# A change to a kernel

A Trainium2 kernel in raw Bass. Each change is traced through the code before it is run; then its result is given, and at the end why.

## The inputs

From the reference program:

~~~python
D_MODEL = 1024
BATCH = 1
SEQ = 256
DEPTH = 2
EPS = 1e-5
HEAD_DIM = 64
SSD_HEADS = 8
SSD_WIDTH = SSD_HEADS * HEAD_DIM
SSD_GROUPS = 2
SSD_STATE = 128
SSD_CHUNK = 128
CONV_K = 4
XBC_WIDTH = SSD_WIDTH + 2 * SSD_GROUPS * SSD_STATE
MOBA_HEADS = 4
MOBA_WIDTH = MOBA_HEADS * HEAD_DIM
MOBA_BLOCK = 256
MOBA_TOPK = 3
MOBA_QBLOCK = 64
SWA_HEADS = 4
SWA_KV_HEADS = 2
SWA_WIDTH = SWA_HEADS * HEAD_DIM
SWA_KV_WIDTH = SWA_KV_HEADS * HEAD_DIM
SWA_WINDOW = 128
SWA_BLOCK = 128
MIX_WIDTH = SSD_WIDTH + MOBA_WIDTH + SWA_WIDTH
N_IN = SSD_WIDTH + XBC_WIDTH + SSD_HEADS + 3 * MOBA_WIDTH + SWA_WIDTH + 2 * SWA_KV_WIDTH
PEER_HEADS = 8
PEER_TOPK = 16
PEER_NKEYS = 128
PEER_EXPERTS = PEER_NKEYS * PEER_NKEYS
PEER_DKEY = 256
PEER_HALF = PEER_DKEY // 2
PEER_CHUNK = 128
NSA_HEADS = 8
NSA_HEAD_DIM = 64
NSA_KV_HEADS = 2
NSA_GROUP = NSA_HEADS // NSA_KV_HEADS
NSA_WIDTH = NSA_HEADS * NSA_HEAD_DIM
KV_WIDTH = NSA_KV_HEADS * NSA_HEAD_DIM
CMP_LEN = 32
CMP_STRIDE = 16
def setup_inputs(seed=0):
    out = dict(first_inputs(seed))
    for name, value in second_inputs(seed + 1).items():
        if name != "x":
            out[name + "_2"] = value
    return out
def setup_inputs(seed=0):
    import zlib
    import numpy as np
    out = dict(_drawn_inputs(seed))
    spreads = {}
    factors = {'norm2_g': 2.884,
     'conv_b': 4.935,
     'ssd_norm_g': 3.953,
     'moba_norm_g': 4.514,
     'swa_sinks': 3.444,
     'swa_norm_g': 4.372,
     'ffn1_pre_g_2': 2.911,
     'ffn1_post_g_2': 3.714,
     'nsa_out_g_2': 3.427,
     'ret_gn_g_2': 6.096,
     'mix_post_g_2': 3.098,
     'xa_pre_g_2': 3.483,
     'xa_post_g_2': 3.343,
     'ffn2_pre_g_2': 5.3,
     'ffn2_post_g_2': 7.359}
    for name, (base, spread) in spreads.items():
        noise = np.random.default_rng([zlib.crc32(name.encode()), seed]).standard_normal(out[name].shape)
        drawn = base * np.exp(spread * noise) if base else spread * noise
        out[name] = __import__('jax').numpy.asarray(drawn.astype(out[name].dtype))
    for name, factor in factors.items():
        out[name] = (out[name] * factor).astype(out[name].dtype)
    return out
~~~

## The kernel

This version passes the check below. Parts that the changes do not touch are left out, as marked.

~~~python
from contextlib import ExitStack
import concourse.bass as bass
import numpy as np
from concourse import mybir
F32 = mybir.dt.float32
F32R = mybir.dt.float32r
BF16 = mybir.dt.bfloat16
U32 = mybir.dt.uint32
ALU = mybir.AluOpType
ACT = mybir.ActivationFunctionType
AX = mybir.AxisListType
P = 128
DEPTH = 2
D = 1024
T = 256
TT = T // P
KC = D // P
NBLK = 512
TILE = KC * NBLK
RING = 4
ADA_DVE = 6
PART = TILE // 2
NEG = -1e30
LOWEST = -3.0e38
HD = 64
# ... lines 26 to 39 left out
D_FF = 2816
FC = D_FF // P
NSA_H, NSA_G = 8, 2
NCMP = (T - 32) // 16 + 1
JP = 16
# ... lines 45 to 62 left out
        self.next = 0
        self.fills = {}
        self.tiles = {}
        self.parts = {}
        self.last_part = {}
    def fill(self, name, n, bank=None, times=1, parts=0, of=None, last=None, start=0):
        for i in range(start, start + n):
            b = self.next if bank is None else bank + i
            if bank is None:
                self.next = (b + 1) % 8
            self.fills[name, i] = (b, self.count[b], self.fill_count[b])
            self.count[b] += times
            if last:
                self.last_part[name, i] = name, last[i]
            elif parts:
                self.last_part[name, i] = of or name, i if parts == 1 else i // 2 * parts + parts - 1
            else:
                self.fill_count[b] += times
# ... lines 81 to 86 left out
def plan_first(before=None):
# ... lines 88 to 138 left out
def plan_second(before):
    p = Plan([c + b for c, b in zip(before.count, before.bank_base)], 0)
    p.fill_base = [c + b for c, b in zip(before.fill_count, before.fill_base)]
    for f in ("f1", "f2"):
        if f == "f2":
# ... lines 144 to 166 left out
            p.fill("oT", 4)
            p.fill("nout", 4, last=(2, 2, 3, 3))
            p.fill("xk", 4, parts=1)
            p.fill("xv", 4, parts=2)
            p.fill("xT", 4)
            p.fill("xq", 4, parts=1)
            p.fill("xS", XH)
            p.fill("xPT", XH)
            p.fill("xO", XH)
# ... lines 176 to 183 stand in the diff
    assert len(p.parts) % 4 == 0
    return p
# ... lines 186 to 197 left out
class At:
    def __init__(self, plan, l, banks_filled, banks_emptied, tiles_landed, tiles_used, ps, ring, part):
        self.plan, self.l, self.part = plan, l, part
        self.bf, self.be, self.tl, self.tu = banks_filled, banks_emptied, tiles_landed, tiles_used
        self.ps, self.ring = ps, ring
    def bank(self, name, i=0):
        return self.ps[:, self.plan.fills[name, i][0], :]
# ... lines 205 to 207 left out
    def free(self, name, i=0, it=0):
        b, n = self._use(name, i, it)
        return self.be[b], n + 1
    def filled(self, name, i=0, it=0):
        if (name, i) in self.plan.last_part:
            return self.part(self.plan, self.l, *self.plan.last_part[name, i]).done()
        b, _, n = self.plan.fills[name, i]
        return self.bf[b], self.l * self.plan.fill_count[b] + it + (self.plan.fill_base[b] + n + 1)
    def emptied(self, name, i=0, it=0):
        b, n = self._use(name, i, it)
        return self.be[b], n + 2
    def fill_sem(self, name, i=0):
        return self.bf[self.plan.fills[name, i][0]]
    def empty_sem(self, name, i=0):
        return self.be[self.plan.fills[name, i][0]]
# ... lines 223 to 241 left out
class Part:
# ... lines 243 to 251 left out
        return self.sems["upper_used"], self._count(0)
    def upper_copied(self):
        return self.sems["lower_ready"], self._count(RAW - SPLIT)
    def upper(self):
        return self.sems["upper_ready"], self._count(0)
    def lower_free(self):
        return self.sems["parts_done"], self._count(0)
    def lower(self):
        return self.sems["lower_ready"], self._count(RAW)
    def done(self):
        return self.sems["parts_done"], self._count(SPLIT)
# ... lines 263 to 268 left out
def two_mixers_and_peer_then_nsa_retention_memory(nc, a, out, gates_dram, mem_dram, ada_dram):
# ... lines 270 to 273 left out
    with ctx:
# ... lines 275 to 280 left out
        work_at = -(-nc.sbuf_base // 32) * 32
        work = sb("work", 16384)
        scr_at = -(-nc.sbuf_base // 32) * 32
        scr = sb("scr", 6144)
# ... lines 285 to 290 left out
        hT_at = -(-nc.sbuf_base // 32) * 32
# ... lines 292 to 303 left out
        upper_ready, upper_used = sem("upper_ready"), sem("upper_used")
        lower_ready, parts_done = sem("lower_ready"), sem("parts_done")
# ... lines 306 to 312 left out
        def S(name):
            if name not in signals:
                signals[name] = sem(name)
            return signals[name]
        def expert_part(l, it, n):
            return Part(it + (firsts[l].turn_base + firsts[l].turns - TURNS), n, piece_sems)
        def part(plan, l, name, i, after=0):
            return Part(l * plan.turns + plan.turn_base, plan.parts[name, i] + after, piece_sems)
# ... lines 321 to 330 left out
        def view(buf, at_, n, pat=None, **kw):
            v = buf[:, at_:at_ + n]
            return v.rearrange(pat, **kw) if pat else v
# ... lines 334 to 375 left out
        ada_row = [scr[0:1, c:c + NBLK // 2] for c in (512, 5888)]
        def ada_sub(s):
            return view(work, 14336 + NBLK * (s % 4), NBLK)
        gates_in = view(scr, 768, 4096, "p (b g i t) -> p b g i t", b=2, g=16, i=8)
        gact = [view(b, at_ + 1024 * j, 1024, "p (u c t) -> p u c t", u=2, c=2)
                for b, at_, n in ((mod, 2048, 3), (rowp, 0, 3), (work, 0, 14)) for j in range(n)]
        def parts_at(name, shape, at_):
            return nc.alloc_sbuf_tensor_at(name, shape, F32R, offset=at_)
        raw = ring[:, 0:2, :].rearrange("p s (r n) -> p (s r) n", r=2)
        upper = parts_at("weights_upper", [P, 2, PART], ring_at + 4 * 2 * TILE)
        lower = parts_at("weights_lower", [P, 2, PART], ring_at + 4 * 3 * TILE)
        hT_up = parts_at("hT_upper", [P, KC, T], hT_at)
# ... lines 388 to 394 stand in the diff
               parts_at("positions_lower", [P, 2, JP, 30], work_at + 4 * 8688))
# ... lines 396 to 401 stand in the diff
        qr = view(work, 3072, 1024, "p (c t) -> p c t", c=4)
        kr = view(work, 4096, 1024, "p (c t) -> p c t", c=4)
        vr = view(work, 5120, 1024, "p (a n) -> p a n", a=TT)
# ... lines 405 to 407 left out
        sel = [view(b, at_ + 384 * j, 384) for b, at_, n in
               ((work, 10800, 3), (work, 1024, 2), (scr, 3072, 2), (work, 14336, 1)) for j in range(n)]
        ro = view(work, 3072, 1024, "p (a n) -> p a n", a=TT)
        Zsum = view(scr, 2048, 960, "p (s j n) -> p s j n", s=2, j=JP)
        retm = view(work, 14832, RH * 384, "p (h n) -> p h n", h=RH)
        memnT = view(scr, 0, 2048, "p (c t) -> p c t", c=KC)
# ... lines 414 to 452 left out
                sp.sem_inc(S("held"), 1)
# ... lines 454 to 456 left out
            sp.sem_inc(S("held"), 1)
# ... lines 458 to 520 left out
        def _(g):
# ... lines 522 to 532 left out
            for l in range(DEPTH):
                g.wait_ge(*part(firsts[l], 0, "wq", 7).lower())
                for n in range(2 * CHOOSE + SPLIT):
                    p_ = expert_part(l, 0, n)
# ... lines 537 to 541 left out
        def _(pe):
            mm = nc.tensor.matmul
# ... lines 544 to 552 left out
                    pe.sem_inc(S("held"), 1)
# ... lines 554 to 562 left out
            def scaled_transposes(k, name, value, busy=0):
                if busy:
                    keep_busy(k, name, busy)
                for t in range(TT):
                    pe.wait_ge(S("diag"), value + (t + 1))
                    pe.sem_inc(S("held"), 1)
                    for i in range(4):
                        if t == 0:
                            pe.wait_ge(*k.free(name, i))
                        for e in range(2):
                            c = 2 * i + e
                            m = mm(k.bank(name, i)[:, (2 * e + t) * P:(2 * e + t + 1) * P],
                                   x[:, t, c * P:(c + 1) * P], diag[:, t, :], start=True, stop=True,
                                   skip_group_check=True)
                        if t == TT - 1:
                            m.then_inc(k.fill_sem(name, i), 1)
            def wait_for_half(fresh, half, c):
                k, name, signal, value, *turned = fresh
                if half == 0:
                    pe.wait_ge(S(signal), value + ((c // 2 + 2) % 4 if turned else c // 2) + 1)
                else:
                    pe.wait_ge(*k.emptied(name, c // 2))
            def halves_of(p_, c):
                return (w[:, p_.r % SPLIT, :].rearrange("p (c n) -> p c n", c=c) for w in (upper, lower))
            def by_feature(p_, bank, src, fresh=None):
                up, lo = halves_of(p_, KC)
                pe.wait_ge(*p_.upper())
                for e in range(2):
                    for n in range(2):
                        for c in range(KC):
                            if fresh and e == 0 and c % 2 == 0:
                                wait_for_half(fresh, n, c)
                            s_ = src[n] if fresh else src[1 - n]
                            m = mm(bank[:, e * T:(e + 1) * T], up[:, c, e * P:(e + 1) * P], s_[:, c, :],
                                   start=(e == 0 and n == 0 and c == 0), stop=False, skip_group_check=True)
                m.then_inc(upper_used, 1)
                pe.wait_ge(*p_.lower())
                for e in range(2):
                    for c in range(KC):
                        m = mm(bank[:, e * T:(e + 1) * T], lo[:, c, e * P:(e + 1) * P], src[0][:, c, :],
                               start=False, stop=(c == KC - 1), skip_group_check=True)
                m.then_inc(parts_done, 1)
# ... lines 605 to 610 stand in the diff
                    pe.wait_ge(*k.free(name, fill + t))
                for i in range(first_tile, tiles):
                    p_ = part(k.plan, l, name, tile + i)
                    up, lo = halves_of(p_, 4)
                    mine = range(4 * i, min(4 * i + 4, chunks))
                    pe.wait_ge(*p_.upper())
                    for t in range(TT):
                        for n in range(2):
# ... lines 619 to 626 stand in the diff
                                       skip_group_check=True)
                    m.then_inc(upper_used, 1)
                    pe.wait_ge(*p_.lower())
                    for t in range(TT):
                        for c in mine:
                            m = mm(k.bank(name, fill + t)[:, 0:cols], src[0][:, c, t * P:(t + 1) * P],
                                   lo[:, c - 4 * i, 0:cols], start=False, stop=(c == chunks - 1),
                                   skip_group_check=True)
                    m.then_inc(parts_done, 1)
            def half_by_token(k, l, name, i, src=hT2, fresh=None):
                nb, later = i % 2, i // 2
                first_c = KC // 2 * (1 - later)
                p_ = part(k.plan, l, name, i)
                up, lo = halves_of(p_, 4)
                for t in range(TT if not later else 0):
                    pe.wait_ge(*k.free(name, 2 * nb + t))
                pe.wait_ge(*p_.upper())
                for t in range(TT):
                    for n in range(2):
                        for c in range(4):
                            if fresh and nb == 0 and t == 0 and c % 2 == 0:
                                wait_for_half(fresh, n, first_c + c)
# ... lines 649 to 651 left out
                m.then_inc(upper_used, 1)
                pe.wait_ge(*p_.lower())
# ... lines 654 to 657 left out
                m.then_inc(parts_done, 1)
# ... lines 659 to 675 left out
            for l in range(DEPTH):
# ... lines 677 to 686 left out
                        pe.sem_inc(S("held"), 1)
# ... lines 688 to 775 left out
                for i in range(4):
                    if i % 2 == 0:
                        signal, banks = ("att_out", (2, 3)) if i == 0 else ("ssd_out", (0, 1))
# ... lines 779 to 797 left out
                def ada_rows(n):
                    for tile in range(ADA_TILES if l + 1 < DEPTH else 0):
                        if ada_sub_step(KC * tile + KC - 1) + 2 == n:
                            pe.wait_ge(*k.free("row", 0, tile))
                            pe.wait_ge(S("ada_used"), KC * tile + KC)
                            mm(k.bank("row")[0:1, :], ones[:, 0:1], ada_acc[tile % 2], start=True, stop=True,
                               skip_group_check=True).then_inc(k.fill_sem("row"), 1)
# ... lines 805 to 827 left out
                for i in range(4):
                    pe.wait_ge(*k.free("acc", i))
                    mm(k.bank("acc", i), zeros, cst[:, 0:NBLK], start=True, stop=False, skip_group_check=True)
                def second_layer(n, t, u):
                    p_ = expert_part(l, 0, n)
                    up, lo = halves_of(p_, 2)
                    def one_pass(src, w):
                        for c in range(2):
                            for t_ in range(TT):
                                for dh in range(2):
                                    m = mm(k.bank("acc", 2 * t_ + dh), src[:, u, c, t_ * P:(t_ + 1) * P],
                                           w[:, c, dh * NBLK:(dh + 1) * NBLK], start=False, stop=False,
                                           skip_group_check=True)
                        return m
                    pe.wait_ge(*p_.upper())
                    pe.wait_ge(S("gated"), l * (2 * TURNS) + t * 2 + (u + 1))
                    one_pass(hid_lo, up)
                    one_pass(hid_up, up).then_inc(upper_used, 1)
                    pe.wait_ge(*p_.lower())
                    one_pass(hid_up, lo).then_inc(parts_done, 1)
# ... lines 848 to 851 left out
                for i in range(4):
                    mm(k.bank("acc", i)[:, 0:2], zeros, cst[:, 0:2], start=False, stop=True,
                       skip_group_check=True).then_inc(k.fill_sem("acc", i), 1)
            with pe.Fori(0, DEPTH) as l:
                k = at(second, l)
# ... lines 857 to 866 stand in the diff
                    parts_by_feature(k, l, "nin", i, fresh=(k, "nT", "upper_gain", (l * 4 + 1) * 4))
                def all_scores(name, c0):
                    for i in range(NSA_H):
# ... lines 870 to 875 left out
                def all_values(name, turned, src, c0):
                    pe.wait_ge(*k.free(name, 0))
                    pe.wait_ge(*k.free(name, 1))
                    for i in range(NSA_H):
                        pe.wait_ge(*k.emptied(turned, i))
# ... lines 881 to 885 left out
                pe.wait_ge(*k.emptied("nin", 5))
# ... lines 887 to 891 left out
                for i in range(4):
                    pe.wait_ge(*k.emptied("ret", i))
                for i in range(RH):
                    pe.wait_ge(*k.free("rS", i))
# ... lines 896 to 913 left out
                for i in range(4):
                    s = i // 2
                    p_ = part(second, l, "cw1", i)
                    up, lo = halves_of(p_, JP // 2)
                    def one_pass(z, w, start=False, stop=False):
                        for j in range(JP // 2):
                            m = mm(k.bank("hid")[0:30, s * T:(s + 1) * T], z[:, s, JP // 2 * (i % 2) + j, :],
                                   w[:, j, :], start=(start and j == 0), stop=(stop and j == JP // 2 - 1),
                                   skip_group_check=True)
# ... lines 923 to 933 left out
                pe.sem_inc(S("held"), 1)
# ... lines 935 to 974 left out
                for t in range(TT):
                    pe.wait_ge(*k.free("cO", t))
                    for g_ in range(2):
                        m = mm(k.bank("cO", t)[:, g_ * T:(g_ + 1) * T], cPT[:, (2 * t + g_) * P:(2 * t + g_ + 1) * P],
                               vcbd[:, g_, :, :].rearrange("p r d -> p (r d)"), start=True, stop=True,
                               skip_group_check=True)
                    m.then_inc(k.fill_sem("cO", t), 1)
                for i in range(4):
                    if i % 2 == 0:
                        signal, banks = ("ret_out", (2, 3)) if i == 0 else ("nsa_out", (0, 1))
# ... lines 985 to 1012 left out
                for i in range(XH):
                    pe.wait_ge(*k.emptied("xPT", i))
                    pe.wait_ge(*k.free("xO", i))
                    for e in range(2):
                        for c in range(2):
                            v0 = i * 2 * P + e * P
                            m = mm(k.bank("xO", i)[:, e * T:(e + 1) * T], vx[:, c, v0:v0 + P],
                                   PTx[:, i, c * T:(c + 1) * T], start=(c == 0), stop=(c == 1),
                                   skip_group_check=True)
                    m.then_inc(k.fill_sem("xO", i), 1)
# ... lines 1023 to 1026 left out
        def _(act):
# ... lines 1028 to 1037 left out
            def take(k, name, i, dst, func=ACT.Copy, src=None, **kw):
                act.wait_ge(*k.filled(name, i))
                f(dst, k.bank(name, i) if src is None else src, func, **kw).then_inc(k.empty_sem(name, i), 1)
# ... lines 1041 to 1048 left out
            def upper_part(p_):
                act.wait_ge(*p_.landed())
                act.wait_ge(*p_.upper_free())
                act.wait_ge(*p_.upper_copied())
                f(upper[:, p_.r % SPLIT, :], raw[:, p_.r, :], ACT.Copy).then_inc(upper_ready, 1)
            def parts_ahead(plan, l, name, first_, n):
# ... lines 1055 to 1064 stand in the diff
            act.wait_ge(S("c_in"), 16)
            f(cT, craw, ACT.Silu).then_inc(S("cond"), 1)
            act.dma_start(x[:, :, :], a["x"][0].rearrange("(a p) n -> p a n", a=TT)).then_inc(S("x_in"), 16)
# ... lines 1068 to 1099 left out
                def ahead(name, first_, n=1):
                    parts_ahead(firsts[l], 0, name, first_, n)
# ... lines 1102 to 1112 left out
                act.sem_inc(S("held"), 1)
# ... lines 1114 to 1182 left out
                    act.sem_inc(S("held"), 1)
# ... lines 1184 to 1230 left out
            def rows(l, name, n, signal):
                act.dma_start(mod[:, R2[name]:R2[name] + n],
                              a["row2"][bass.ds(l, 1), R2[name]:R2[name] + n].broadcast_to([P, n]))\
                    .then_inc(S(signal), 16)
# ... lines 1235 to 1247 left out
            with act.Fori(0, DEPTH) as l:
                k = at(second, l)
                def upper_gains(name, g0):
                    for i in range(4):
# ... lines 1252 to 1258 stand in the diff
                    parts_ahead(second, l, name, first_, n)
                def before(n, t):
# ... lines 1261 to 1263 left out
                def after(n, name, i, factor):
                    if i == 2:
                        act.wait_ge(S("first_half"), (l * 4 + (n + 1)) * TT)
                        act.sem_inc(S("held"), 1)
                    act.wait_ge(*k.filled(name, i))
# ... lines 1269 to 1273 left out
                upper_part(part(second, l, "f1gu", 0))
                rows(l, "f2", D, "row_f2_in")
                act.wait_ge(S("col_in"), l * 16 + 16)
                act.sem_inc(S("held"), 1)
                def ffn(name, n):
                    upper_gains(name + "T", K2[name])
                    if name == "f1":
                        upper_part(part(second, l, "f1gu", 1))
                    else:
                        for i in range(4):
                            act.wait_ge(*k.emptied("f2T", i))
                        act.dma_start(colp[:, 0:K2["end"]],
# ... lines 1286 to 1298 stand in the diff
                        after(n, name + "d", i, 0.5)
                ffn("f1", 0)
                for t in range(TT):
                    before(1, t)
# ... lines 1303 to 1312 left out
                for t in range(TT):
                    act.wait_ge(*k.filled("nsv", t))
                    act.sem_inc(S("held"), 1)
                    f(stat(152 + 24 * t, 24), k.bank("nsv", t)[:, 256:280], ACT.Sigmoid)
                for t in range(TT):
                    f(vt2[:, t, 0:256], k.bank("nsv", t)[:, 0:256], ACT.Copy).then_inc(k.empty_sem("nsv", t), 1)
# ... lines 1319 to 1330 left out
                act.wait_ge(*k.filled("hid"))
                f(hidc[0:30, :], k.bank("hid")[0:30, :], ACT.Silu).then_inc(k.empty_sem("hid"), 1)
# ... lines 1333 to 1336 left out
                f(stat(264, 8), stat(256, 8), ACT.Sqrt).then_inc(S("ret_rstd"), 1)
                act.wait_ge(S("cmax"), l + 1)
                f(cS[:, :], cS[:, :], ACT.Exp).then_inc(S("cexp"), 1)
# ... lines 1340 to 1348 stand in the diff
                    after(1, "nout", i, 1.0)
                for i in range(4):
                    ahead("xk", i)
                    take(k, "xk", i, kx[:, 2 * i:2 * i + 2, :])
                    if i < TT:
                        before(2, i)
# ... lines 1355 to 1363 left out
                for i in range(XH):
# ... lines 1365 to 1367 left out
                        m = f(Px[:, i, t * T:(t + 1) * T], k.bank("xS", i)[:, t * T:(t + 1) * T], ACT.Exp,
                              bias=st[:, 272 + j:273 + j], accum_out=st[:, 280 + j:281 + j])
# ... lines 1370 to 1376 stand in the diff
                    after(2, "xo", i, 1.0)
                for t in range(TT):
                    before(3, t)
# ... lines 1380 to 1383 left out
        def _(v):
            def mean_squares(parts, n):
                for j, (src, junk) in enumerate(parts):
                    v.tensor_tensor_reduce(out=junk, in0=src, in1=src, scale=1.0 / n[j], scalar=0.0, op0=ALU.mult,
                                           op1=ALU.add, accum_out=SS[:, j:j + 1])
# ... lines 1389 to 1394 left out
            def take(k, name, i, dst, src=None, scale=1.0):
                v.wait_ge(*k.filled(name, i))
                v.tensor_scalar(dst, k.bank(name, i) if src is None else src, scale, None, ALU.mult)\
                    .then_inc(k.empty_sem(name, i), 1)
            def masked_max(k, name, i, bias, dst, heads, top):
                v.wait_ge(*k.filled(name, i))
                v.sem_inc(S("held"), 1)
                for t in range(TT):
                    c = slice(0, P) if t == 0 else slice(P, 3 * P)
                    j = top + t * heads + i
                    m = v.tensor_tensor_reduce(out=dst[:, c], in0=k.bank(name, i)[:, c], in1=bias[:, c],
                                               scale=1.0, scalar=LOWEST, op0=ALU.add, op1=ALU.max,
                                               accum_out=st[:, j:j + 1])
                m.then_inc(k.empty_sem(name, i), 1)
            def lower_part(p_):
                s = p_.r % SPLIT
                v.wait_ge(*p_.upper())
                v.wait_ge(*p_.lower_free())
                v.tensor_tensor(lower[:, s, :], raw[:, p_.r, :], upper[:, s, :].bitcast(F32), ALU.subtract)\
                    .then_inc(lower_ready, 1)
            def parts_ahead(plan, l, name, first_, n):
# ... lines 1416 to 1426 stand in the diff
            v.memset(SS, 1.0)
            v.memset(RS, 1.0)
# ... lines 1429 to 1431 left out
            for l in range(DEPTH):
# ... lines 1433 to 1442 left out
                def modulated(shift, signal):
# ... lines 1444 to 1447 left out
                    for t in range(TT):
                        v.tensor_tensor(h[:, t, :], h[:, t, :], mod[:, shift:shift + D], ALU.add)\
                            .then_inc(S(signal), 1)
                for i in range(0 if l else 12):
                    if i == RING:
                        v.wait_ge(S("par1_in"), 32)
                        v.wait_ge(S("x_in"), 16)
                        v.sem_inc(S("held"), 1)
# ... lines 1456 to 1491 left out
                def ahead(name, first_, n=1):
                    parts_ahead(firsts[l], 0, name, first_, n)
                lower_tokens(k, "hT", hT1[1], "upper1", l * 12)
                ahead("xbc", 0, 4)
                r, nr, ab, u, y, d_, ln, dt, aa = (stat(24 + 16 * j, 16) for j in range(9))
# ... lines 1497 to 1671 left out
                v.sem_inc(S("held"), 1)
# ... lines 1673 to 1761 left out
                        v.sem_inc(S("held"), 1)
# ... lines 1763 to 1793 left out
                            v.sem_inc(S("held"), 1)
# ... lines 1795 to 1818 left out
            with v.Fori(0, DEPTH) as l:
                k = at(second, l)
                def ahead(name, first_, n=1):
                    parts_ahead(second, l, name, first_, n)
# ... lines 1823 to 1847 left out
                        v.sem_inc(S("held"), 1)
# ... lines 1849 to 1866 left out
                def gains(name, g0, value):
                    for i in range(4):
                        v.wait_ge(S("upper_gain"), value + (i + 1))
                        v.sem_inc(S("held"), 1)
                        for c in (2 * i, 2 * i + 1):
                            m = v.scalar_tensor_tensor(out=hT2[1][:, c, :],
                                                       in0=k.bank(name, i)[:, (c % 2) * T:(c % 2 + 1) * T],
                                                       scalar=colp[:, g0 + c:g0 + c + 1],
                                                       in1=hT2[0][:, c, :].bitcast(F32), op0=ALU.mult,
                                                       op1=ALU.subtract)
                        m.then_inc(k.empty_sem(name, i), 1)
                def ffn(name, n):
                    gains(name + "T", K2[name], (l * 4 + n) * 4)
                    if name == "f1":
                        lower_next("f1gu", 1)
                        v.wait_ge(S("const2_in"), 48)
                        v.memset(cPad[:, :], 0.0)
# ... lines 1884 to 1900 stand in the diff
                    if name == "f2":
                        v.wait_ge(S("row_f2_in"), l * 16 + 16)
                        v.sem_inc(S("held"), 1)
# ... lines 1904 to 1914 left out
                for s in range(2):
                    i = 2 + s
                    ahead("nin", i)
                    v.wait_ge(*k.filled("nin", i))
                    b = k.bank("nin", i).rearrange("p (g t) -> p g t", g=2)
                    v.tensor_copy(Z[0:HD, 2 * s:2 * s + 2, :], b[0:HD])
                    v.tensor_copy(Z[HD:P, 2 * s:2 * s + 2, 0:T - 1], b[HD:P, :, 1:T]).then_inc(k.empty_sem("nin", i), 1)
# ... lines 1922 to 1950 left out
                def combine(name, br):
                    for t in range(TT):
# ... lines 1953 to 1955 left out
                        if br == 2:
                            dst = onsa[:, t, :].rearrange("p (h d) -> p h d", d=HD)
# ... lines 1958 to 2025 left out
                v.tensor_tensor(cS, k.bank("cS")[:, 0:240], cb3, ALU.add).then_inc(k.empty_sem("cS"), 1)
# ... lines 2027 to 2029 left out
                v.tensor_tensor(c3, c3, column(stat(120, 16), NCMP), ALU.subtract).then_inc(S("cmax"), 1)
# ... lines 2031 to 2041 left out
                def maxima(name, top, signal):
# ... lines 2043 to 2045 left out
                    v.tensor_scalar(stat(top + 16, 16), stat(top, 16), -1.0, None, ALU.mult).then_inc(S(signal), 1)
# ... lines 2047 to 2053 left out
                v.wait_ge(*k.filled("cPT"))
                v.tensor_copy(cPT[:, :], k.bank("cPT")).then_inc(k.empty_sem("cPT"), 1)
                ahead("rg", 0, 2)
                v.drain()
                for t in range(TT):
# ... lines 2059 to 2065 stand in the diff
                    v.scalar_tensor_tensor(out=h[:, t, 0:512], in0=onsa[:, t, :], scalar=RS[:, t:t + 1],
# ... lines 2067 to 2073 stand in the diff
                    v.tensor_scalar(memT2[0][:, c, :], memnT[:, c, :], colp[:, K2["mem"] + c:K2["mem"] + c + 1], None,
                                    ALU.mult)
                v.drain()
                for c in range(KC):
                    m = v.scalar_tensor_tensor(out=memT2[1][:, c, :], in0=memnT[:, c, :],
                                               scalar=colp[:, K2["mem"] + c:K2["mem"] + c + 1],
                                               in1=memT2[0][:, c, :].bitcast(F32), op0=ALU.mult, op1=ALU.subtract)
# ... lines 2081 to 2089 left out
                for i in range(XH):
                    v.wait_ge(*k.filled("xS", i))
# ... lines 2092 to 2096 left out
                for i in range(XH):
                    v.wait_ge(*k.emptied("xS", i))
                    v.reciprocal(stat(288 + 2 * i, 2), stat(280 + 2 * i, 2))
                    v.drain()
                    for t in range(TT):
# ... lines 2102 to 2108 stand in the diff
                ahead("xo", 2)
                ffn("f2", 3)
                v.drain().then_inc(S("second_done"), 1)
# ... lines 2112 to 2147 left out
def weight_tiles(w, rows=D):
    kk, n = w.shape
    kg, nb = -(-kk // D), -(-n // NBLK)
# ... lines 2151 to 2155 left out
def t_tiles(w):
    kk, n = w.shape
    kg, nb = -(-kk // (4 * P)), -(-n // NBLK)
# ... lines 2159 to 2163 left out
def kernel(**inputs):
# ... lines 2165 to 2169 left out
    for l in range(DEPTH):
# ... lines 2171 to 2182 left out
        gu = [np.stack([f_tiles(p[f"ffn{f}_w_{s}_2"][l]) for s in ("gate", "up")], 1).reshape(FC, P, PART)
# ... lines 2184 to 2212 left out
    mem_dram = nc.dram_tensor("memory", (P, KC * T), F32, kind="Internal").ap()
# ... lines 2214 to 2217 left out
~~~

## The check

Each version is built for the chip and then run in the instruction-level simulator with its race detector on. The run must end, and the outputs must be finite and agree with the reference within bounds. A version can fail by a data race, a semaphore race, a deadlock, NaN or inf, wrong values, a read of memory that it has not written, or a refusal by the build. The simulator fills memory that was never written with NaN and refuses most reads of bytes that still belong to an earlier tile.

## Change 1, to the kernel above

~~~diff
--- before.py
+++ after.py
@@ -176,8 +176,9 @@
             p.fill("xo", 4, parts=2)
         p.parted(f + "gu", FC)
         p.parted(f + "d", 12)
+        p.next += p.next % 2
         p.fill(f + "T", 4)
-        p.fill(f + "gu", FC, parts=1)
+        p.fill(f + "gu", 2 * FC, last=[i // 2 for i in range(2 * FC)])
         p.fill(f + "d", 4, parts=6)
     p.turns = len(p.parts) // 4
     p.turn_base = before.turn_base + before.turns
@@ -388,7 +389,10 @@
         hT1 = hT_up, parts_at("hT1_lower", [P, KC, T], mod_at)
         hid_up = parts_at("hidden_upper", [P, 2, 2, T], h_at)
         hid_lo = parts_at("hidden_lower", [P, 2, 2, T], h_at + 4 * 4 * T)
-        hT2 = hT_up, parts_at("hT2_lower", [P, KC, T], work_at + 4 * 12288)
+        step = (hT_at - work_at - 4 * 12288) // (4 * T)
+        hT2_span = parts_at("hT2_span", [P, step + KC, T], work_at + 4 * 12288)
+        hT2 = hT2_span[:, step:step + KC, :], hT2_span[:, 0:KC, :]
+        hT2_both = [hT2_span[:, c:c + step + 1:step, :] for c in range(KC)]
         hid2 = (parts_at("ffn_upper", [P, FC, T], work_at),
                 parts_at("ffn_lower", [P, FC, T], work_at + 4 * FC * T))
         Zp2 = (parts_at("positions_upper", [P, 2, JP, 30], work_at + 4 * 7728),
@@ -396,6 +400,7 @@
         memT2 = (parts_at("memT_upper", [P, KC, T], work_at),
                  parts_at("memT_lower", [P, KC, T], work_at + 4 * 10240))
         sgate = view(scr, 2048, 1024, "p (b n) -> p b n", b=2)
+        sup = view(scr, 3072, 1024, "p (b n) -> p b n", b=2)
         qn = view(work, 0, 1024, "p (c t) -> p c t", c=4)
         Z = view(work, 1024, 1024, "p (c t) -> p c t", c=4)
         kk = view(work, 2048, 1024, "p (c t) -> p c t", c=4)
@@ -605,6 +610,33 @@
             def parts_by_feature(k, l, name, i, src=hT2, fresh=None):
                 pe.wait_ge(*k.free(name, i))
                 by_feature(part(k.plan, l, name, i), k.bank(name, i), src, fresh if i == 0 else None)
+            def doubled_by_feature(k, l, name, i, fresh):
+                p_ = part(k.plan, l, name, i)
+                up, lo = halves_of(p_, KC)
+                banks = [k.bank(name, 2 * i + e) for e in range(2)]
+                for e in range(2):
+                    pe.wait_ge(*k.free(name, 2 * i + e))
+                pe.wait_ge(*p_.upper())
+                for e in range(2):
+                    w = up[:, :, e * P:(e + 1) * P]
+                    if i == 0:
+                        for n in range(2):
+                            for c in range(KC):
+                                if e == 0 and c % 2 == 0:
+                                    wait_for_half(fresh, n, c)
+                                m = mm(banks[e][:, (1 - n) * T:(2 - n) * T], w[:, c, :], hT2[n][:, c, :],
+                                       start=(n == 0 and c == 0), stop=False, skip_group_check=True)
+                    else:
+                        for c in range(KC):
+                            m = mm(banks[e].rearrange("p (n t) -> p n t", n=2), w[:, c, :], hT2_both[c],
+                                   start=(c == 0), stop=False, skip_group_check=True)
+                m.then_inc(upper_used, 1)
+                pe.wait_ge(*p_.lower())
+                for e in range(2):
+                    for c in range(KC):
+                        m = mm(banks[e][:, T:2 * T], lo[:, c, e * P:(e + 1) * P], hT2[0][:, c, :],
+                               start=False, stop=(c == KC - 1), skip_group_check=True)
+                m.then_inc(parts_done, 1)
             def parts_by_token(k, l, name, tile, fill, tiles=2, chunks=KC, cols=NBLK, src=hT2, fresh=None,
                                 made=None, first_tile=0):
                 for t in range(TT if first_tile == 0 else 0):
@@ -619,8 +651,8 @@
                             for c in mine:
                                 if fresh and t == 0 and c % 2 == 0:
                                     wait_for_half(fresh, n, c)
-                                if made and t == 0 and n == 0 and c % 2 == 0:
-                                    pe.wait_ge(*k.emptied(made, c + 1))
+                                if made is not None and t == 0 and n == 0 and c % 2 == 0:
+                                    pe.wait_ge(S("hidden"), made + (c // 2 + 1))
                                 s_ = src[n] if fresh else src[1 - n]
                                 m = mm(k.bank(name, fill + t)[:, 0:cols], s_[:, c, t * P:(t + 1) * P],
                                        up[:, c - 4 * i, 0:cols], start=(n == 0 and c == 0), stop=False,
@@ -857,10 +889,10 @@
                 def ffn(f, n):
                     scaled_transposes(k, f + "T", (l * 4 + n) * TT, busy=5 if n else 8)
                     for i in range(FC):
-                        parts_by_feature(k, l, f + "gu", i, fresh=(k, f + "T", "upper_gain", (l * 4 + n) * 4))
+                        doubled_by_feature(k, l, f + "gu", i, (k, f + "T", "upper_gain", (l * 4 + n) * 4))
                     for nb in range(2):
                         parts_by_token(k, l, f + "d", 6 * nb, 2 * nb, tiles=6, chunks=FC, src=hid2,
-                                       made=f + "gu" if nb == 0 else None)
+                                       made=l * FC + n // 3 * (FC // 2) if nb == 0 else None)
                 ffn("f1", 0)
                 scaled_transposes(k, "nT", (l * 4 + 1) * TT, busy=6)
                 for i in range(6):
@@ -1055,10 +1087,10 @@
                 for i in range(first_, first_ + n):
                     if plan.parts[name, i] + SPLIT < len(plan.parts):
                         upper_part(part(plan, l, name, i, after=SPLIT))
-            def upper_tokens(k, name, signal, banks=range(4)):
+            def upper_tokens(k, name, signal, banks=range(4), to=hT_up):
                 for i in banks:
                     act.wait_ge(*k.filled(name, i))
-                    f(hT_up[:, 2 * i:2 * i + 2, :].rearrange("p c t -> p (c t)"), k.bank(name, i), ACT.Copy)\
+                    f(to[:, 2 * i:2 * i + 2, :].rearrange("p c t -> p (c t)"), k.bank(name, i), ACT.Copy)\
                         .then_inc(S(signal), 1)
             act.dma_start(craw, a["c"]).then_inc(S("c_in"), 16)
             act.dma_start(cst[:, :], a["const1"]).then_inc(S("const_in"), 16)
@@ -1252,7 +1284,7 @@
                         act.wait_ge(*k.filled(name, i))
                         act.sem_inc(S("held"), 1)
                         for c in (2 * i, 2 * i + 1):
-                            m = f(hT_up[:, c, :], k.bank(name, i)[:, (c % 2) * T:(c % 2 + 1) * T], ACT.Copy,
+                            m = f(hT2[0][:, c, :], k.bank(name, i)[:, (c % 2) * T:(c % 2 + 1) * T], ACT.Copy,
                                   scale=colp[:, g0 + c:g0 + c + 1])
                         m.then_inc(S("upper_gain"), 1)
                 def ahead(name, first_, n=1):
@@ -1286,13 +1318,23 @@
                                       a["col2"][bass.ds(l + 1, 1)].rearrange("o p n -> p (o n)"))\
                             .then_inc(S("col_in"), 16)
                     for i in range(0, FC, 2):
+                        j = i // 2
+                        past = n // 3 * (FC // 2) + j
+                        def first_halves(dst, part_):
+                            for e in range(2):
+                                act.wait_ge(*k.filled(name + "gu", 2 * part_ + e))
+                                act.sem_inc(S("held"), 1)
+                                m = f(dst[:, e * T:(e + 1) * T], k.bank(name + "gu", 2 * part_ + e)[:, 0:T], ACT.Copy)
+                            m.then_inc(S("first_halves"), 1)
                         ahead(name + "gu", i)
-                        act.wait_ge(*k.filled(name + "gu", i))
-                        if i >= 4:
-                            act.wait_ge(*k.emptied(name + "gu", i - 3))
-                        f(sgate[:, i // 2 % 2, :], k.bank(name + "gu", i), ACT.Silu)\
-                            .then_inc(k.empty_sem(name + "gu", i), 1)
+                        if past >= 2:
+                            act.wait_ge(S("hidden"), l * FC + (past - 1))
+                        first_halves(sgate[:, j % 2, :], i)
                         ahead(name + "gu", i + 1)
+                        act.wait_ge(S("gate_sum"), l * FC + (past + 1))
+                        act.sem_inc(S("held"), 1)
+                        f(sgate[:, j % 2, :], sgate[:, j % 2, :], ACT.Silu).then_inc(S("gate_silu"), 1)
+                        first_halves(sup[:, j % 2, :], i + 1)
                     for i in range(4):
                         if i % 2 == 0:
                             ahead(name + "d", 3 * i, 6)
@@ -1340,9 +1382,9 @@
                 ahead("rg", 1)
                 for t in range(TT):
                     take(k, "rg", t, gr[:, t, :], ACT.Silu)
-                upper_tokens(k, "oT", "upper2", (2, 3))
+                upper_tokens(k, "oT", "upper2", (2, 3), to=hT2[0])
                 root("two", l + 1)
-                upper_tokens(k, "oT", "upper2", (0, 1))
+                upper_tokens(k, "oT", "upper2", (0, 1), to=hT2[0])
                 for i in range(4):
                     if i % 2 == 0:
                         ahead("nout", i, 2)
@@ -1370,7 +1412,7 @@
                     m.then_inc(k.empty_sem("xS", i), 1)
                 for i in range(XH):
                     take(k, "xPT", i, PTx[:, i, :])
-                upper_tokens(k, "xO", "upper2")
+                upper_tokens(k, "xO", "upper2", to=hT2[0])
                 for i in range(4):
                     if i % 2 == 0:
                         ahead("xo", i, 2)
@@ -1416,11 +1458,11 @@
                 for i in range(first_, first_ + n):
                     if plan.parts[name, i] + SPLIT < len(plan.parts):
                         lower_part(part(plan, l, name, i, after=SPLIT))
-            def lower_tokens(k, name, lower_, signal, before, banks=range(4)):
+            def lower_tokens(k, name, lower_, signal, before, banks=range(4), upper_=hT_up):
                 for n, i in enumerate(banks):
                     v.wait_ge(S(signal), before + (n + 1))
                     v.tensor_tensor(lower_[:, 2 * i:2 * i + 2, :].rearrange("p c t -> p (c t)"), k.bank(name, i),
-                                    hT_up[:, 2 * i:2 * i + 2, :].bitcast(F32).rearrange("p c t -> p (c t)"),
+                                    upper_[:, 2 * i:2 * i + 2, :].bitcast(F32).rearrange("p c t -> p (c t)"),
                                     ALU.subtract).then_inc(k.empty_sem(name, i), 1)
             v.wait_ge(S("const_in"), 16)
             v.wait_ge(S("cond"), 1)
@@ -1884,17 +1926,30 @@
                         v.memset(hidrep.rearrange("p k g n -> p (k g n)"), 0.0)
                     else:
                         ahead("xo", 3)
+                    def halves_added(dst, i):
+                        for e in range(2):
+                            if e == 0:
+                                v.wait_ge(S("first_halves"), l * (2 * FC) + (n // 3 * FC + i + 1))
+                                v.sem_inc(S("held"), 1)
+                            d_ = dst[:, e * T:(e + 1) * T]
+                            v.tensor_tensor(d_, k.bank(name + "gu", 2 * i + e)[:, T:2 * T], d_, ALU.add)\
+                                .then_inc(k.empty_sem(name + "gu", 2 * i + e), 1)
                     for i in range(0, FC, 2):
-                        ahead(name + "gu", i, 2)
-                        v.wait_ge(*k.emptied(name + "gu", i))
-                        v.wait_ge(*k.filled(name + "gu", i + 1))
-                        gate_, up_ = sgate[:, i // 2 % 2, :], k.bank(name + "gu", i + 1)
+                        gate_, up_ = sgate[:, i // 2 % 2, :], sup[:, i // 2 % 2, :]
+                        ahead(name + "gu", i)
+                        halves_added(gate_, i)
+                        v.drain().then_inc(S("gate_sum"), 1)
+                        ahead(name + "gu", i + 1)
+                        halves_added(up_, i + 1)
+                        v.drain()
+                        v.wait_ge(S("gate_silu"), l * FC + (n // 3 * (FC // 2) + i // 2 + 1))
+                        v.sem_inc(S("held"), 1)
                         v.tensor_tensor(hid2[0][:, i:i + 2, :].rearrange("p c t -> p (c t)"), up_, gate_, ALU.mult)
                         v.tensor_tensor(gate_, up_, gate_, ALU.mult)
                         v.drain()
                         v.tensor_tensor(hid2[1][:, i:i + 2, :].rearrange("p c t -> p (c t)"), gate_,
                                         hid2[0][:, i:i + 2, :].bitcast(F32).rearrange("p c t -> p (c t)"),
-                                        ALU.subtract).then_inc(k.empty_sem(name + "gu", i + 1), 1)
+                                        ALU.subtract).then_inc(S("hidden"), 1)
                     ahead(name + "d", 0, 8)
                     first_half(n, 0.5)
                     ahead(name + "d", 8, 2)
@@ -2059,7 +2114,7 @@
                     v.wait_ge(*k.emptied("rg", t))
                     v.tensor_tensor(h[:, t, 512:D], ro[:, t, :], gr[:, t, :], ALU.mult).then_inc(S("ret_out"), 1)
                 combine("cO", 0)
-                lower_tokens(k, "oT", hT2[1], "upper2", l * 8, (2, 3))
+                lower_tokens(k, "oT", hT2[1], "upper2", l * 8, (2, 3), hT2[0])
                 mean_squares([(onsa[:, t, :], tmpB[:, t, :]) for t in range(TT)], [512] * TT)
                 rstd("two", l + 1, EPS2)
                 for t in range(TT):
@@ -2067,7 +2122,7 @@
                                            in1=mod[:, R2["nsa"]:R2["nsa"] + 512], op0=ALU.mult, op1=ALU.mult)\
                         .then_inc(S("nsa_out"), 1)
                 ahead("nout", 0)
-                lower_tokens(k, "oT", hT2[1], "upper2", l * 8 + 2, (0, 1))
+                lower_tokens(k, "oT", hT2[1], "upper2", l * 8 + 2, (0, 1), hT2[0])
                 ahead("nout", 1)
                 v.wait_ge(S("mem_back"), 16)
                 for c in range(KC):
@@ -2102,7 +2157,7 @@
                         p_ = Px[:, i, t * T:(t + 1) * T]
                         m = v.tensor_scalar(p_, p_, stat(288 + 2 * i + t, 1), None, ALU.mult)
                     m.then_inc(S("xprob"), 1)
-                lower_tokens(k, "xO", hT2[1], "upper2", l * 8 + 4)
+                lower_tokens(k, "xO", hT2[1], "upper2", l * 8 + 4, upper_=hT2[0])
                 ahead("xo", 0, 2)
                 first_half(2, 1.0)
                 post_norm(2, "xo", R2["xa"])
~~~

### Trace

1. Hunks in order.
- Plan: `p.next += p.next % 2`, and "gu" becomes `2 * FC` = 44 fills with `last=[i // 2 ...]`.
- Tensors: `hT2_span` covers work offset 12288 through hT, with `hT2` and `hT2_both` as views of it.
- `sup`: scr columns 3072 to 4095.
- PE: `doubled_by_feature` uses two banks per part. `parts_by_token` waits on `hidden`.
- ACT: `to=` on `upper_tokens`, gains written into `hT2[0]`, a new gate loop with `first_halves`, `gate_sum`, `gate_silu` and `hidden`.
- DVE: `upper_` on `lower_tokens`, and `halves_added` in the ffn loop.

2. Plan. For f1, `Plan(..., 0)` appears to start `next` at 0, so T takes banks 0-3. Fill m of gu takes bank (4+m)%8: part 0 has 4,5; part 1 has 6,7; part 2 has 0,1; part 21 has fills 42,43 in banks 6,7. Then d takes 0-3. `last[i]` sends fills 2i and 2i+1 to part i, so `filled` waits on `parts_done` of that part. `count[b]` rises by 1 per fill, and `halves_added` gives one `empty_sem` increment per bank. The counts balance.

3. Can the bump give bank 8? Only with `next` = 7 before f2T. The mixer fills in between are left out, so the parity and value at f2 cannot be formed. This stays open as a build risk.

4. Span indices. `c:c + step + 1:step` yields c and c+step; for c=7 the end is step+8 = step+KC, inside the shape. Index c is `hT2[1][c]` (lower), c+step is `hT2[0][c]` (upper). Is the column order the same in part 0? There n=0 (upper) writes columns T:2T and n=1 (lower) writes 0:T. For i>0 the first of the pair, lower, goes to 0:T. They agree, and `lo` times `hT2[0]` goes to T:2T. The sum of both halves is up·lower + up·upper + lo·upper, the old three-term product.

5. Start flags. Part 0: n=0, c=0 starts on T:2T and clears the whole bank's bits; n=1, c=0 without start finds bits clear on 0:T and overwrites, as the Trainium skill's PSUM page states. For i>0 the start matmul writes all 512 columns, one bank exactly. Each e has its own bank, so no second start clears a live group. Only T:2T gets `stop=True`; that page gives `last_mm` no effect, and "acc" likewise stops on columns 0:2 alone and is read afterwards.

6. Is the moving operand legal? It is [128, 2, 256], partitions from dim 0, later dims along the row, 512 columns. Its step is step*256 elements. The SBUF page puts a limit at 16 bits, 32768 failing, so step must be below 128, meaning hT starts less than 128 KiB after work column 12288. Known contents are 16 KiB of work and 24 KiB of scr; lines 285 to 290 are left out. No overflow is shown.

7. Floor in `step`. If the distance is no multiple of 1024 bytes, `hT2[0]` starts up to 1023 bytes below hT_at, over the preceding buffer. The known sizes, 16384 and 24576 bytes, are multiples of 1024; the rest is not printed. Are values consistent even if shifted? `upper_gains`, both oT calls, xO, `gains` and the three `lower_tokens` calls all use `hT2[0]`, and PE reads `src=hT2`. No printed second-phase access keeps the old address. The overlap with a neighbour remains open only if the division is inexact.

8. ACT loop, pair j=0 of f1, l=0: past=0, no `hidden` wait. Wait for part 0, copy bank 4 columns 0:256 to gate 0:256 and bank 5 to 256:512; `first_halves`=1. DVE waits l*44+0+0+1=1, adds bank columns T:2T, empties banks 4 and 5, drains, `gate_sum`=1. ACT waits 1, silu in place, `gate_silu`=1, then part 1 into sup, `first_halves`=2. DVE waits 2, adds, drains, waits `gate_silu` 1, multiplies, `hidden`=1. Middle pair j=5: past=5, ACT waits `hidden` 4, pairs 0..3 done, and slot 1 was last used by pair 3. Last j=10: waits 9; slot 0 was used by pair 8, the ninth. Good.

9. f2, j=0: past=11, waits `hidden` 10, but slot 0 was last used by f1 pair 10, the eleventh. Is that a race? PE waits `hidden` up to made+11 for f1d, and ACT waits for f1d before the mixers and f2, so the eleventh is already ordered. The same chain through f2d orders layer 1's past=0 and 1. Totals per layer: `first_halves` 44, `gate_sum` 22, `gate_silu` 22, `hidden` 22, matching `2 * FC` and `FC`. Each has one incrementing engine.

10. PSUM collisions. ACT reads 0:T and DVE T:2T of the same bank, which the skill's PSUM page calls a collision if simultaneous. DVE waits `first_halves`, raised by the second ACT copy; ScalarE is strict FIFO, with the increment on an engine instruction. PE reuses a bank only after DVE's empty, later than both readers. `tensor_tensor` has one PSUM input and one SBUF input, which is legal.

11. Same-engine reads after writes. Gate: DVE add, drain, ACT silu, DVE wait. Sup: DVE add, `v.drain()`, then multiply. The in-place gate product drains before the subtract. All closed.

12. Deadlock? For pair i ACT issues `upper_part(i+2)` (needs PE past upper i and lower i ready), then copies part i, then `upper_part(i+3)` (needs PE past upper i+1), then waits `gate_sum`. PE part i+1 needs banks of part i-3, emptied by an earlier DVE pair, and lower i+1, made at DVE's `ahead(i-1)`. DVE's `lower_part(i+2)` needs upper i+2, issued by ACT before its copies; after `gate_sum`, `lower_part(i+3)` needs upper i+3, issued before ACT's `gate_sum` wait. No cycle. At i=20 these are d parts 0 and 1; PE on f1d waits `hidden`, which needs only gu parts 20 and 21 done. Closed.

13. `made`: f1 gives l*22, and `is not None` admits 0; c=20 waits made+11. f2 gives l*22+11, its last wait l*22+22. Both hid2 halves are written before `hidden`: the upper product is drained before the subtract that signals.

14. `sup` memory. Printed users of scr 3072-4095 are `gates_in`, a first-phase view, and `sel`, a second-phase view that the mixer uses between f1 and f2; Zsum ends at 3008, memnT at 2048. Every half is written by ACT before DVE reads it. Placement of `cPad`, `hidrep` and the second constants is left out, so an unseen overlap cannot be ruled out. No printed line places one there.

15. Weighing. Arithmetic, counts, bank release and ordering close on the printed lines. The riskiest new access is DVE's read-modify of gate halves in banks ACT has just read, closed by `v.wait_ge(S("first_halves"), l * (2 * FC) + (n // 3 * FC + i + 1))`. What remains open is the unseen distance to hT, the bank bump at 7 and the unseen scr tenants. The forecast is that the version passes.

Verdict before the run: it passes the check (chance of passing: 73 in 100).

### Result

The version passed the check. It also gave the right result on a Trainium2 chip.

## Why change 1 passed

A near version read memory that it had not written, or went out of bounds:

~~~text
RuntimeError: Attempt to read data for sbuf tensor hT2_span_58 (id: 27) accessed memory that's potentially conflicting with
  - hT_upper_53 (line 384, 
~~~

From that version to this one:

~~~diff
--- before.py
+++ after.py
@@ -390,7 +390,7 @@
         hid_up = parts_at("hidden_upper", [P, 2, 2, T], h_at)
         hid_lo = parts_at("hidden_lower", [P, 2, 2, T], h_at + 4 * 4 * T)
-        hT2 = hT_up, parts_at("hT2_lower", [P, KC, T], work_at + 4 * 12288)
         step = (hT_at - work_at - 4 * 12288) // (4 * T)
         hT2_span = parts_at("hT2_span", [P, step + KC, T], work_at + 4 * 12288)
+        hT2 = hT2_span[:, step:step + KC, :], hT2_span[:, 0:KC, :]
         hT2_both = [hT2_span[:, c:c + step + 1:step, :] for c in range(KC)]
         hid2 = (parts_at("ffn_upper", [P, FC, T], work_at),
@@ -1088,8 +1088,8 @@
                     if plan.parts[name, i] + SPLIT < len(plan.parts):
                         upper_part(part(plan, l, name, i, after=SPLIT))
-            def upper_tokens(k, name, signal, banks=range(4)):
+            def upper_tokens(k, name, signal, banks=range(4), to=hT_up):
                 for i in banks:
                     act.wait_ge(*k.filled(name, i))
-                    f(hT_up[:, 2 * i:2 * i + 2, :].rearrange("p c t -> p (c t)"), k.bank(name, i), ACT.Copy)\
+                    f(to[:, 2 * i:2 * i + 2, :].rearrange("p c t -> p (c t)"), k.bank(name, i), ACT.Copy)\
                         .then_inc(S(signal), 1)
             act.dma_start(craw, a["c"]).then_inc(S("c_in"), 16)
@@ -1285,5 +1285,5 @@
                         act.sem_inc(S("held"), 1)
                         for c in (2 * i, 2 * i + 1):
-                            m = f(hT_up[:, c, :], k.bank(name, i)[:, (c % 2) * T:(c % 2 + 1) * T], ACT.Copy,
+                            m = f(hT2[0][:, c, :], k.bank(name, i)[:, (c % 2) * T:(c % 2 + 1) * T], ACT.Copy,
                                   scale=colp[:, g0 + c:g0 + c + 1])
                         m.then_inc(S("upper_gain"), 1)
@@ -1383,7 +1383,7 @@
                 for t in range(TT):
                     take(k, "rg", t, gr[:, t, :], ACT.Silu)
-                upper_tokens(k, "oT", "upper2", (2, 3))
+                upper_tokens(k, "oT", "upper2", (2, 3), to=hT2[0])
                 root("two", l + 1)
-                upper_tokens(k, "oT", "upper2", (0, 1))
+                upper_tokens(k, "oT", "upper2", (0, 1), to=hT2[0])
                 for i in range(4):
                     if i % 2 == 0:
@@ -1413,5 +1413,5 @@
                 for i in range(XH):
                     take(k, "xPT", i, PTx[:, i, :])
-                upper_tokens(k, "xO", "upper2")
+                upper_tokens(k, "xO", "upper2", to=hT2[0])
                 for i in range(4):
                     if i % 2 == 0:
@@ -1459,9 +1459,9 @@
                     if plan.parts[name, i] + SPLIT < len(plan.parts):
                         lower_part(part(plan, l, name, i, after=SPLIT))
-            def lower_tokens(k, name, lower_, signal, before, banks=range(4)):
+            def lower_tokens(k, name, lower_, signal, before, banks=range(4), upper_=hT_up):
                 for n, i in enumerate(banks):
                     v.wait_ge(S(signal), before + (n + 1))
                     v.tensor_tensor(lower_[:, 2 * i:2 * i + 2, :].rearrange("p c t -> p (c t)"), k.bank(name, i),
-                                    hT_up[:, 2 * i:2 * i + 2, :].bitcast(F32).rearrange("p c t -> p (c t)"),
+                                    upper_[:, 2 * i:2 * i + 2, :].bitcast(F32).rearrange("p c t -> p (c t)"),
                                     ALU.subtract).then_inc(k.empty_sem(name, i), 1)
             v.wait_ge(S("const_in"), 16)
@@ -2115,5 +2115,5 @@
                     v.tensor_tensor(h[:, t, 512:D], ro[:, t, :], gr[:, t, :], ALU.mult).then_inc(S("ret_out"), 1)
                 combine("cO", 0)
-                lower_tokens(k, "oT", hT2[1], "upper2", l * 8, (2, 3))
+                lower_tokens(k, "oT", hT2[1], "upper2", l * 8, (2, 3), hT2[0])
                 mean_squares([(onsa[:, t, :], tmpB[:, t, :]) for t in range(TT)], [512] * TT)
                 rstd("two", l + 1, EPS2)
@@ -2123,5 +2123,5 @@
                         .then_inc(S("nsa_out"), 1)
                 ahead("nout", 0)
-                lower_tokens(k, "oT", hT2[1], "upper2", l * 8 + 2, (0, 1))
+                lower_tokens(k, "oT", hT2[1], "upper2", l * 8 + 2, (0, 1), hT2[0])
                 ahead("nout", 1)
                 v.wait_ge(S("mem_back"), 16)
@@ -2158,5 +2158,5 @@
                         m = v.tensor_scalar(p_, p_, stat(288 + 2 * i + t, 1), None, ALU.mult)
                     m.then_inc(S("xprob"), 1)
-                lower_tokens(k, "xO", hT2[1], "upper2", l * 8 + 4)
+                lower_tokens(k, "xO", hT2[1], "upper2", l * 8 + 4, upper_=hT2[0])
                 ahead("xo", 0, 2)
                 first_half(2, 1.0)
~~~

The kernel holds because every printed second-phase write and read of the transposed operand now goes through one tensor. `hT2_both[c]` pairs a lower chunk with an upper chunk `step` rows away, so one matmul reads both through `hT2_span`. The keeping line is `hT2 = hT2_span[:, step:step + KC, :], hT2_span[:, 0:KC, :]`, with `to=hT2[0]` and `f(hT2[0][:, c, :], ...)` sending the writers there and `upper_=hT2[0]` the VectorE reads.

The near version kept `hT2 = hT_up, parts_at("hT2_lower", ...)`. ScalarE wrote the halves as `hT_upper` and VectorE the others as `hT2_lower`. Part 0 read them under those names. The first read through the span is in the `else:` branch, from part 1 on. The message names a read of `hT2_span_58` that conflicts with `hT_upper_53`; it is cut after that entry, so `hT2_lower` as a further one is likely, and the reading instruction is not named.

The deciding rule comes from the message and the check's text: most reads as one allocated tensor of bytes last written as another are refused. The near version's data and addresses were likely sound there, if the distance to hT is a whole number of 1024-byte rows, but that was not run.

The trace in hindsight. The forecast was right. Step 7 decided it: it listed the gains, oT and xO writers and the `lower_tokens` readers and found all of them on `hT2[0]`. It argued this by address and value, and never stated that the simulator assigns bytes to the allocated tensor, which is what broke the near version. Steps 3, 6, 7 and 14 rested on left-out lines: the bank number at f2T, the distance to hT, its remainder by 1024 and the other tenants of scr; step 2 guessed the starting bank. The pass settles that no bank index 8 arises and that no tenant conflict is reported; the chip run shows that the strided two-chunk operand is usable there.

To carry over. When a change adds a wide tensor over bytes that other fixed-offset tensors already name, list the last write of those bytes before each read through the new name, and check that it goes through the same allocated tensor and not merely to the same address.
